# A change to a kernel

A Trainium2 kernel in raw Bass. Each change is traced through the code before it is run; then its result is given, and at the end why.

## The inputs

From the reference program:

~~~python
D_MODEL = 2048
BATCH = 1
SEQ = 256
DEPTH = 1
NSA_HEADS = 8
NSA_KV_HEADS = 2
NSA_GROUP = NSA_HEADS // NSA_KV_HEADS
HEAD_DIM = 128
NSA_DIM = NSA_HEADS * HEAD_DIM
NSA_KV_DIM = NSA_KV_HEADS * HEAD_DIM
CMP_BLOCK = 32
CMP_STRIDE = 16
SEL_BLOCK = 64
SEL_TOPK = 16
WINDOW = 512
WIN_Q_BLOCK = 128
SEL_Q_BLOCK = 64
ROPE_THETA = 10000.0
FORCE_SCORE = 1e9
DN_HEADS = 8
DN_HEAD_DIM = 128
DN_DIM = DN_HEADS * DN_HEAD_DIM
DN_CHUNK = 64
CONV_K = 4
D_FF = -(-(8 * D_MODEL) // (3 * 256)) * 256
NORM_EPS = 1e-6
NEG_INF = -1e30
IN_SPLITS = (NSA_DIM, 6 * NSA_KV_DIM, 3 * NSA_HEADS, 3 * DN_DIM, DN_DIM, DN_HEADS, DN_HEADS, 2 * D_MODEL)
N_IN = sum(IN_SPLITS)
D_MIX = D_MODEL
RWKV_HEAD = 64
RWKV_WIDTH = D_MIX // 2
RWKV_HEADS = RWKV_WIDTH // RWKV_HEAD
DECAY_LORA = 64
AAA_LORA = 64
GATE_LORA = 160
GN_EPS = 64e-5
QK_NOPE = 128
QK_ROPE = 64
V_HEAD = 128
MLA_WIDTH = D_MIX - RWKV_WIDTH
MLA_HEADS = MLA_WIDTH // V_HEAD
Q_LORA = 512
KV_LORA = 512
Q_BLOCK = 128
CONV_W = 3
def setup_inputs(seed=0):
    out = dict(first_inputs(seed))
    for name, value in second_inputs(seed + 1).items():
        if name != "x":
            out[name + "_2"] = value
    return out
def setup_inputs(seed=0):
    import zlib
    import numpy as np
    out = dict(_drawn_inputs(seed))
    spreads = {}
    factors = {'norm1_w': 3.36,
     'dn_norm_w': 6.308,
     'cmp_pe_k': 8.0,
     'cmp_pe_v': 8.0,
     'norm2_w': 3.164,
     'rwkv_w2_2': 30.72,
     'rwkv_k_k_2': 13.705,
     'rwkv_gn_w_2': 10.665,
     'rwkv_gn_b_2': 29.752,
     'mla_q_norm_g_2': 8.0,
     'mla_kv_norm_g_2': 5.349,
     'ffn_conv_b_2': 18.685,
     'rwkv_k_a_2': 2.95,
     'ffn_norm_g_2': 4.994}
    for name, (base, spread) in spreads.items():
        noise = np.random.default_rng([zlib.crc32(name.encode()), seed]).standard_normal(out[name].shape)
        drawn = base * np.exp(spread * noise) if base else spread * noise
        out[name] = jnp.asarray(drawn.astype(out[name].dtype))
    for name, factor in factors.items():
        out[name] = (out[name] * factor).astype(out[name].dtype)
    return out
~~~

## The kernel

This version passes the check below. Parts that the changes do not touch are left out, as marked.

~~~python
import itertools
from contextlib import ExitStack
import numpy as np
import concourse.bass as bass
from concourse import mybir
F32 = mybir.dt.float32
F32R = mybir.dt.float32r
I32 = mybir.dt.int32
ALU = mybir.AluOpType
ACT = mybir.ActivationFunctionType
AX = mybir.AxisListType
MUL, ADD, SUB, MAX = ALU.mult, ALU.add, ALU.subtract, ALU.max
SEQ = 256
# ... lines 14 to 24 left out
LOTS = [(0, 16), (16, 32), (32, 44)]
STREAMS = 2
OUT = [[0, 1, 2, 3], [8, 9, 10, 11, 12, 13, 14, 15, 4, 5, 6, 7]]
# ... lines 28 to 34 stand in the diff
       for lev in range(3, 7) for x in "ab"]
GATES = [("tr", ("PE", 0.57), ("ACT", 0.25)), ("act", ("ACT", 0.26, "exp"), ("DVE", 1.1)), ("exp", ("ACT", 1.83)), ("sp", ("DVE", 1.6)),
         ("cs", ("PE", 0.42), ("ACT", 0.15), ("DVE", 0.1)), ("kdf", ("ACT", 0.15, "exp"))]
DELTA = [("tanh", ("ACT", 1.4, "exp")), ("silu", ("DVE", 1.8)), ("sq", ("ACT", 0.96)), ("ss", ("PE", 1.75), ("ACT", 1.05, "sqrt")),
         ("rec0", ("DVE", 3.27)), ("rec1", ("DVE", 3.27)), ("nrm", ("DVE", 2.8)), ("gb", ("PE", 0.87), ("ACT", 0.52, "exp"), ("DVE", 1.2)),
         ("ge", ("ACT", 2.35, "exp")), ("kk", ("PE", 1.75), ("DVE", 1.63)), ("lt", ("PE", 0.45), ("+POOL", 2.2), ("ACT", 0.5)),
# ... lines 41 to 76 left out
def shaped(a, *dims):
    if len(dims) == 2:
        return a.rearrange("p (a b) -> p a b", a=dims[0])
    return a.rearrange("p (a b c) -> p a b c", a=dims[0], b=dims[1])
# ... lines 81 to 84 left out
class Count:
    def __init__(self, sem, known):
        self.sem, self.known, self.n, self.at = sem, known, 0, {}
    def inc(self, *name):
        self.n += 1
        if name:
            assert name not in self.at, name
            self.at[name] = self.n
        return 1
    def after(self, *name):
        return 1 if self.known is None else self.known[name]
    def also(self, *name):
        assert name not in self.at, name
        self.at[name] = self.n
    def last(self):
        return max(self.n, 1)
# ... lines 101 to 103 left out
    def take(self, *dims):
        size = 1
        for d in dims:
            size *= d
        a = self.ap[:, self.at:self.at + size]
        self.at += size
        assert self.at <= self.n, (self.at, self.n)
        return a if len(dims) == 1 else shaped(a, *dims)
class Unit:
    def __init__(self, kind, key, name, kt, bank):
        self.kind, self.key, self.name, self.kt, self.bank = kind, key, name, kt, bank
        self.parts = []
    def first(self):
        return self.parts[0][0]
    def end(self):
        return self.parts[-1][0]
# ... lines 120 to 122 left out
        self.ends, self.starts, self.mark = {}, {}, {}
# ... lines 124 to 135 left out
    def cols(self, kind, key, name, kt, cl, k0=0):
# ... lines 137 to 144 left out
def plan(banks):
# ... lines 146 to 148 left out
    def rows(kind, key, name, kt, cl, k0=0):
# ... lines 150 to 164 left out
    def dn(g, first=0, past=4):
# ... lines 166 to 212 left out
    def ffn(f, names):
# ... lines 214 to 220 left out
        def down(n):
# ... lines 222 to 233 left out
    last = list(range(RK0 + 256, RK0 + 288)) + [-1] * 32 + list(range(CQ0 + 1024, CQ0 + 1088))
# ... lines 235 to 245 left out
    uq = [list(range(192 * h, 192 * h + 128)) for h in range(8)]
# ... lines 247 to 273 left out
    def take(self, c=None, *name):
        b = self.banks[self.n % len(self.banks)]
        self.n += 1
        before = self.freed.get(b)
        self.freed[b] = (c, name)
        return b, before
# ... lines 280 to 299 left out
def arrange(main, sides):
    engines = list(main)
    free, at, given = {e: 0.0 for e in engines}, {e: 0 for e in engines}, {}
# ... lines 303 to 327 left out
    def tail(s, n):
        stack = [(s, n)]
        while stack:
            s_, n_ = stack[-1]
# ... lines 332 to 337 left out
            own = sum(c + LAG[x.strip("+")] for x, c, *_ in sides[s_][n_][1] if x[0] != "+")
# ... lines 339 to 351 left out
    def arm(s):
        n, t, of = chain[s]
        while n < len(sides[s]) and (n, -1) not in armed[s]:
            _, parts, needs = sides[s][n]
# ... lines 356 to 366 left out
    while left:
# ... lines 368 to 371 left out
        for e in engines:
# ... lines 373 to 382 left out
            if can:
                first = min(c[0] for c in can) + 0.02
# ... lines 385 to 387 left out
        assert best is not None, [(e, main[e][at[e]]) for e in engines if at[e] < len(main[e])]
# ... lines 389 to 395 left out
        free[e] = t + cost
# ... lines 397 to 402 left out
        name, parts, _ = sides[s][n]
        number += 1
        places[e][s].append(((place, number), name))
        start, last = behind(parts, i)
# ... lines 407 to 412 left out
        k, end = whole[s]
        end = max(end, free[e])
# ... lines 415 to 419 left out
def build(nc, known=None):
# ... lines 421 to 436 left out
    with ctx:
# ... lines 438 to 448 left out
        def count(name):
            counts[name] = Count(ctx.enter_context(nc.semaphore(name)), known and known[name])
            return counts[name]
# ... lines 452 to 454 left out
        xT_ = sb("xT", 16 * SEQ)
# ... lines 456 to 464 left out
        y_at = place[0]
        yT_ = sb("yT", 16 * SEQ)
        u_at = place[0]
        NU = (room - u_at) // 64 * 64
        U_ = sb("U", NU)
        hr = sb("hr", 32 * SEQ, F32R, at=h_at)
        yur = sb("yur", 16 * SEQ + NU, F32R, at=y_at)
        def split_tiles(at, n):
            return shaped(yur[:, at - y_at:at - y_at + n * SEQ], n, SEQ)
        ps = [ctx.enter_context(nc.psum_tensor(f"ps{i}", [128, 512], F32)) for i in range(8)]
        used, hi, lo = count("s_used"), count("s_hi"), count("s_lo")
        mpe, mact, mdve, mpool = count("s_main_pe"), count("s_main_act"), count("s_main_dve"), count("s_main_pool")
# ... lines 477 to 480 left out
        lact, ldve = count("s_lora_act"), count("s_lora_dve")
# ... lines 482 to 496 left out
        xT = shaped(xT_[:, :], 16, SEQ)
        hx, hxr = [shaped(a[:, :], 16, 2, SEQ) for a in (hx_, hr)]
        hhF, hlF, hh, hl = hx[:, :, 0, :], hx[:, :, 1, :], hxr[:, :, 0, :], hxr[:, :, 1, :]
        axr = shaped(yur[:, u_at - y_at + 256:u_at - y_at + 256 + 64 * SEQ], 32, 2, SEQ)
# ... lines 501 to 511 left out
        ar = Arena(U_[:, :], NU)
        rtmp = ar.take(SEQ)
        mark1 = ar.at
        qT = ar.take(8, SEQ)
        ksT, kwT = ar.take(2, SEQ), ar.take(2, SEQ)
        vs, vw = ar.take(2, 256), ar.take(2, 256)
# ... lines 518 to 525 left out
        ar.at = at0
# ... lines 527 to 546 left out
        sg = [rtmp, ar.take(SEQ)]
        ar.at = mark1
        mixT = ar.take(16, SEQ)
# ... lines 550 to 556 stand in the diff
        ar.at = mark1 + 64 * SEQ
        tb = ar.take(4, SEQ)
        gp = ar.take(4, 258)
        cb = ar.take(4, SEQ)
        ub = ar.take(4, SEQ)
        ar.at = (ar.at + 31) // 16 * 16
        sqs, acc = ar.take(2, 512), ar.take(512)
        ar.at = mark1
# ... lines 565 to 577 left out
        for _ in range(STREAMS):
# ... lines 579 to 582 left out
            end = ar.at
# ... lines 584 to 599 left out
        y_high = [[yh_at[k // 8] + SEQ * (k % 8) for k in range(16)],
# ... lines 601 to 627 left out
        for name, first, count_, branches in (("nsa", [("nsa", len(sides["nsa"]))], 12, 3),
                                              ("mla", [("mla", 7)], 4, 1)):
# ... lines 630 to 670 left out
        for x, t, of in (("uv", 0, [("rw0", 2 * len(RECUR) + taken), ("rw1", len(RECUR))]),
# ... lines 672 to 674 left out
            halves_at.setdefault(mark[x] + {0: 0, 2: 1, 4: -1, 6: 0}[t], []).append((1, t, of))
        halved = {mark[x]: (mark[x] - 1, 0) for x in ("up0", "up1", "out1")}
        halved[mark["out0"]] = mark["uv"] + 1, 0
        halved[mark["out1"] + 1] = mark["out1"], 2
        for g in range(2, 4):
            needs[units[index[("dn", g, 0, 0)]].first()] = [("cv", 3 * (g - 2) + 3)]
# ... lines 681 to 690 stand in the diff
        for u in units:
            before[u.i] = last.get(u.bank)
            last[u.bank] = u.i
        for m, (name, _, kt, cl) in enumerate(blocks):
            if len(cl) == 128 and name not in WHOLE or name.startswith("cmp"):
                cost = [TILE33 if name in WHOLE else TILE] * kt
# ... lines 697 to 700 left out
            starts, ends = p.starts.get(m, []), p.ends.get(m, [])
            for k, c in enumerate(cost):
                first = [u for u in starts if u.parts[0][3] // 128 * kt == k or len(cost) == 1]
                of = [("lo", m)] if k == 0 and m in order and m >= AHEAD else []
                of += [("parts", halved[m][0])] if m in halved and k == halved[m][1] else []
                of += (needs.get(m, []) if k == 0 else []) + [("free", before[u.i]) for u in first if before[u.i] is not None]
                gives = [("used", m)] if k == len(cost) - 1 else []
                gives += [("end", u.i) for u in ends if k == len(cost) - 1 or len(ends) == 2 and u is ends[0] and k == kt - 1]
# ... lines 709 to 716 stand in the diff
                if sums_x(u):
                    work["DVE"].append((m - 0.75, JOIN, [("end", u.i)], [("free", u.i)]))
                    work["ACT"].append((m - 0.75, 0.0, [], []))
# ... lines 720 to 731 stand in the diff
            n = blocks[x][2] * len(blocks[x][3]) / BLK if split_too else 0.0
            hold = 0.65 * len(halves_at.get(m, []))
            of = [("used", x - RING)] if split_too and x >= RING else []
            of += [("used", split_[order[x] - HIGH])] if split_too and order[x] >= HIGH else []
            work["ACT"].append((m, HIGHS * n + 0.8 * hold, of + [k for h in halves_at.get(m, []) for k in h[2]], [("hi", x)]))
# ... lines 737 to 750 left out
        FIRSTS = {ends[0].i for ends in p.ends.values() if len(ends) == 2}
        SUMS = {index[("dn", 0, 0, 1)]: "norm1", index[("gate", 1, 0)]: "norm2", index[("lora", 0)]: "attn_g",
                index[("gate", 2, 0)]: "ffn_g"}
        def summed_in(u):
            if u.kind == "wo":
                return "norm2"
            if u.kind == "down" and u.key[1] == 2:
                return ("attn_g", "final_g")[u.key[0] - 1]
            return "ffn_g" if u.kind == "wout" and u.key[0] == 1 else ""
        def raw_of(q):
            return ws[q % STREAMS]["raw"][q // STREAMS % 2]
        def place_of(u):
            key = u.key
            if u.kind == "gate":
                return gp[:, key[1] % 4, 2:258] if key[0] == 2 else cb[:, key[1] % 4, :]
            if u.kind == "fup":
# ... lines 767 to 774 stand in the diff
                g, n, h = key
                return zr[g % 2][:, h, :] if n == 3 else raw[g % 2][:, 2 * n + h, 3:259]
            if u.kind in ("q", "kc", "vc", "ks", "kw"):
                return {"q": qT, "kc": kcT, "vc": vcT, "ks": ksT, "kw": kwT}[u.kind][:, key[0], :]
            if u.kind == "lora":
                return lraw[:, key[0], 1:257]
            if u.kind == "rw":
                return raw_of(key[0])[:, key[1], 1:257]
            if u.kind == "lat":
                return (cqT, ckvT)[key[0] // 4][:, key[0] % 4, :]
            assert u.kind in ("uq", "uk"), u.kind
            return (flat if u.kind == "uq" else kn)[:, key[0], :]
        def normed(u):
# ... lines 788 to 797 stand in the diff
            def mm(out, l, r, start, stop):
                return e.matmul(out, l, r, start=start, stop=stop)
            def tr(out, i):
                return e.transpose(out, i, ident)
            def sums(tag):
# ... lines 803 to 808 left out
                        i = mm(ps[7][:, 0:SEQ], ones, a, n == 0, n == 3)
                else:
                    for c in (0, SEQ)[:2 if tag == "attn_g" else 1]:
# ... lines 812 to 826 stand in the diff
                    return split_tiles(y_high[u.kind == "wout"][t], 1)[:, 0, :], yl[:, t, :]
                if u.kind == "wo":
                    return mixh[:, k, :], mixl[:, k, :]
                if u.kind == "down":
                    at = 16 * (u.key[1] % 2) + k
                    return ah[:, at, :], al[:, at, :]
                if u.kind == "uq":
                    return cqT[:, k, :], None
                if u.kind in ("uk", "uv"):
                    return ckvT[:, k, :], None
                return hh[:, k, :], hl[:, k, :]
            def ready(u, k):
# ... lines 839 to 846 left out
                elif u.kind == "wout" and u.key[1] == 0 and k % 2 == 0:
                    e.wait_ge(mdve.sem, mdve.after("yl", 1, OUT[u.key[0]][k]))
# ... lines 849 to 852 left out
            def main():
                e.wait_ge(s_c0, 16)
                last = {}
                for u in units:
                    prev = last.get(u.bank)
                    last[u.bank] = u
                    out = ps[u.bank]
                    for n, (m, k0, kt, off) in enumerate(u.parts):
# ... lines 861 to 864 left out
                                e.wait_ge(lo.sem, lo.after(m))
                            else:
                                e.wait_ge(s_ring[m % RING], 16 * (m // RING + 1))
# ... lines 868 to 874 stand in the diff
                        at = (m % RING) * BLK + off
                        g = (order[m] % HIGH) * BLK + off if m in order else 0
                        first, ends = n == 0, n == len(u.parts) - 1
                        if u.kind in ("vs", "vw", "uv"):
                            for i in range(2):
                                for k in range(kt):
# ... lines 881 to 889 left out
                                    wh = high[:, g + k * nc_:g + k * nc_ + 256]
# ... lines 891 to 893 left out
                        else:
                            for k in range(kt):
# ... lines 896 to 899 left out
                                start, stop = first and k == 0, ends and k == kt - 1
                                if m not in order:
                                    if u.kind in ("cmpkc", "cmpvc"):
                                        t = mm(out[0:33, 0:128], Bb[:, k0 + k, :], ring[:, w], start, stop)
                                    else:
# ... lines 905 to 915 stand in the diff
                        if off + 128 >= nc_ or u.kind in ("vs", "vw", "uv"):
                            t.then_inc(used.sem, used.inc(m))
                        else:
                            t.then_inc(mpe.sem, mpe.inc("first", u.i))
                    if u.i in SUMS:
                        sums(SUMS[u.i])
                e.wait_ge(mpool.sem, mpool.after("acc", "final_g", 14))
                e.wait_ge(mact.sem, mact.after("sq", "final_g", 15))
# ... lines 924 to 927 left out
                i.then_inc(mpe.sem, mpe.inc("sum", "final_g"))
# ... lines 929 to 931 left out
                i.then_inc(mpe.sem, mpe.inc("rows"))
# ... lines 933 to 970 left out
                def take(c, *name):
                    b, before = rota.take(c, *name)
                    if before is not None:
                        e.wait_ge(before[0].sem, before[0].after(*before[1]))
                    return b
# ... lines 976 to 1062 left out
            def nsa_first():
                take = turns(Rota([3]))
                def compress(key, w2, is_k):
                    b = take(ndve, "x", key)
                    e.wait_ge(mact.sem, mact.after("free", index[("cmp" + key,)]))
# ... lines 1068 to 1113 left out
                            e.wait_ge(mact.sem, mact.after("free", index[("vw",)]))
# ... lines 1115 to 1175 left out
                            e.wait_ge(vc_.sem, vc_.after("S", q))
# ... lines 1177 to 1203 left out
                            t.then_inc(pc.sem, pc.inc("S", q))
# ... lines 1205 to 1213 left out
            def mla_first():
# ... lines 1215 to 1225 left out
                e.wait_ge(mact.sem, mact.after("free", index[("uq", 11)]))
# ... lines 1227 to 1229 left out
                e.wait_ge(ldve.sem, ldve.after("kpe"))
                rope(kpe[:, 0:1, :], 2, 1)
                yield "rk"
            def mla(s):
                take = turns(Rota([(7, 2)[s]]))
                for n in range(s, 4, 2):
# ... lines 1236 to 1239 left out
                    if n == s:
                        e.wait_ge(adve.sem, adve.after("kpe"))
                        e.wait_ge(mact.sem, mact.after("free", index[("uk", 7)]))
# ... lines 1243 to 1259 left out
                    if n == s:
                        e.wait_ge(mact.sem, mact.after("free", index[("uv", 3)]))
# ... lines 1262 to 1273 left out
        def _(e):
            def copy(out, i, scale=1.0):
                return e.activation(out, i, ACT.Copy, scale=scale)
            def taken_in(tag, t):
                if tag == "final_g":
                    copy(flat[:, t, :], xT[:, t, :], scale=C(tag, t, t + 1)).then_inc(mact.sem, mact.inc("hh", tag, t))
                else:
                    copy(hh[:, t, :], xT[:, t, :], scale=C(tag, t, t + 1)).then_inc(mact.sem, mact.inc("hh", tag, t))
# ... lines 1282 to 1286 left out
                e.activation(sqs[:, t % 2, 0:SEQ], xT[:, t, :], ACT.Square).then_inc(mact.sem, mact.inc("sq", tag, t))
            def root(tag, before=None):
                e.wait_ge(mpe.sem, mpe.after("sum", tag))
# ... lines 1290 to 1293 left out
            def high_of_y(block_, t):
# ... lines 1295 to 1299 left out
                else:
# ... lines 1301 to 1304 left out
                    elif t == 2:
                        e.wait_ge(adve.sem, adve.after("kpe"))
                    else:
                        for s in range(STREAMS):
                            e.wait_ge(rpe[s].sem, rpe[s].after("lw", 6 + s))
# ... lines 1310 to 1316 stand in the diff
                    return
                if u.i in FIRSTS:
                    e.wait_ge(mpe.sem, mpe.after("first", u.i))
                else:
                    e.wait_ge(used.sem, used.after(u.end()))
                if u.kind in ("vs", "vw"):
                    e.wait_ge(gact.sem, gact.after("rcol"))
                    for i in range(2):
                        c = copy((vs if u.kind == "vs" else vw)[:, i, :], ps[u.bank][:, SEQ * i:SEQ * i + SEQ], scale=rcol[:, i:i + 1])
                        c.then_inc(mact.sem, mact.inc("free", u.i) if i else mact.inc())
                    return
                if u.kind == "uv":
                    a = key[0]
                    copy(vm[:, :, 256 * a:256 * a + 256], shaped(ps[u.bank][:, :], 2, SEQ)).then_inc(mact.sem, mact.inc("free", u.i))
                    return
                if u.kind in ("cmpkc", "cmpvc"):
                    if u.kind == "cmpvc":
                        e.wait_ge(npe.sem, npe.after("x", "kc"))
                    copy(hidT[0:33, :], ps[u.bank][0:33, 0:128]).then_inc(mact.sem, mact.inc("free", u.i))
                    return
                if u.kind == "gate":
                    f, t = key
                    if t >= 4:
                        e.wait_ge(mdve.sem, mdve.after("tb", f, t - 4))
# ... lines 1341 to 1346 left out
                elif u.kind == "mg":
                    t = key[0] * 16 + key[1]
                    if t >= 4:
# ... lines 1350 to 1359 stand in the diff
                        c, name = (ddve, ("zz", g - 2)) if n == 3 else (cdve, ("conv", 2, g - 2))
                        e.wait_ge(c.sem, c.after(*name))
                elif u.kind == "q" and key[0] == 7:
                    e.wait_ge(gpe.sem, gpe.after("gl"))
                elif u.kind == "lora":
                    e.wait_ge(mpool.sem, mpool.after("pads"))
                elif u.kind == "rw":
                    q, j = key
                    if q >= 2 * STREAMS:
                        e.wait_ge(rpe[q % STREAMS].sem, rpe[q % STREAMS].after("rows", q - 2 * STREAMS))
                    else:
# ... lines 1371 to 1377 stand in the diff
                    e.wait_ge(mdve.sem, mdve.after("free", u.i))
                    taken_in(summed_in(u), key[-1])
                elif u.kind == "gate" and key[0] == 1:
                    tanh_of(u)
                elif u.kind == "mg":
                    t = key[0] * 16 + key[1]
                    e.wait_ge(mpool.sem, mpool.after("sc", u.i))
                    e.activation(sg[t % 4], sg[t % 4], ACT.Tanh, scale=0.5).then_inc(mact.sem, mact.inc("sig", t))
                elif u.kind == "up" and key[0] == 1:
                    e.wait_ge(mdve.sem, mdve.after("m", key[1]))
                    copy(mixh[:, key[1], :], mixT[:, key[1], :]).then_inc(mact.sem, mact.inc("mixh", key[1]))
            def evac2(u):
                if u.kind == "gate" and u.key[0] == 2:
                    tanh_of(u)
                elif u.kind == "fup":
# ... lines 1393 to 1395 left out
                    copy(ah[:, at, :], alF[:, at, :]).then_inc(mact.sem, mact.inc("ah", f, t))
# ... lines 1397 to 1404 left out
            def split(m):
# ... lines 1406 to 1411 left out
                if k >= HIGH:
                    e.wait_ge(used.sem, used.after(split_[k - HIGH]))
                copy(high[:, g:g + n], ring[:, o:o + n]).then_inc(hi.sem, hi.inc(m))
            def main():
                e.wait_ge(s_c0, 16)
                copy(sg[1][:, 0:1], C("eps")).then_inc(mact.sem, mact.inc())
                for i, (a, n) in enumerate(FIRST):
                    e.wait_ge(s_x[i], 16)
                    for t in range(a, a + n):
                        copy(hh[:, t, :], xT[:, t, :], scale=C("norm1", t, t + 1)).then_inc(mact.sem, mact.inc("hh", "norm1", t))
# ... lines 1422 to 1455 left out
                e.wait_ge(mpe.sem, mpe.after("sum", "final_g"))
                e.activation(rcol, ps[7][:, 0:2], ACT.Sqrt, scale=1.0 / DM, bias=C("eps")).then_inc(mact.sem, mact.inc("rt", "final_g"))
            def gates():
                e.wait_ge(gpe.sem, gpe.after("gl"))
                e.wait_ge(s_cst, 16)
                copy(gl, shaped(ps[4][:, 0:256], 2, 128)[:, :, 0:40]).then_inc(gact.sem, gact.inc("gl"))
                copy(rcol, ps[4][:, 256:258]).then_inc(gact.sem, gact.inc("rcol"))
# ... lines 1463 to 1468 left out
                e.activation(sp2, sp2, ACT.Exp).then_inc(gact.sem, gact.inc("exp"))
                e.activation(ea, C("a_log"), ACT.Exp).then_inc(gact.sem, gact.inc("ea"))
                e.wait_ge(gact.sem, gact.after("exp"))
# ... lines 1472 to 1475 left out
                copy(gc16, ps[3][:, 0:16]).then_inc(gact.sem, gact.inc("gct"))
                copy(ngc.rearrange("p a b -> p (a b)"), ps[3][:, 0:16], scale=-1.0).then_inc(gact.sem, gact.inc("ngc"))
# ... lines 1478 to 1481 left out
            def deltanet():
# ... lines 1483 to 1486 left out
                for g in range(4):
# ... lines 1488 to 1518 left out
                    copy(LTm, shaped(ps[b][:, :], 4, 128)).then_inc(dact.sem, dact.inc("lt", g))
# ... lines 1520 to 1522 left out
                    copy(Vr, shaped(ps[b][:, :], 4, 128)).then_inc(dact.sem, dact.inc("vr", g))
# ... lines 1524 to 1530 left out
                    copy(vn[:, :, 0, :], shaped(ps[b][:, 0:256], 2, 128)).then_inc(dact.sem, dact.inc("vn0", g))
# ... lines 1532 to 1534 left out
                    copy(Sd, shaped(ps[b][:, 0:256], 2, 128)).then_inc(dact.sem, dact.inc("sd", g))
# ... lines 1536 to 1591 left out
            def lora():
                e.wait_ge(ldve.sem, ldve.after("head1"))
# ... lines 1594 to 1596 left out
            def trig():
                e.wait_ge(ldve.sem, ldve.after("sin"))
                e.activation(sin2, sin2, ACT.Sin).then_inc(lact.sem, lact.inc("sin"))
                yield "sin1"
                e.wait_ge(ldve.sem, ldve.after("cos"))
                e.activation(cos2, cos2, ACT.Sin).then_inc(lact.sem, lact.inc("cos"))
                yield "cos1"
            def rwkv(s):
# ... lines 1605 to 1612 left out
                for q in range(s, 8, STREAMS):
# ... lines 1614 to 1618 left out
                    else:
                        e.wait_ge(ldve.sem, ldve.after("k_a"))
# ... lines 1621 to 1627 left out
                    copy(w["g"], ps[b][:, 0:256]).then_inc(ac.sem, ac.inc("g", q))
# ... lines 1629 to 1631 left out
                    copy(KK, k, scale=C("k_k", q, q + 1)).then_inc(ac.sem, ac.inc("kk1", q))
# ... lines 1633 to 1650 left out
                    copy(Br, ps[b][:, 256:384]).then_inc(ac.sem, ac.inc("br", q))
                    copy(Kr, ps[b][:, 384:512]).then_inc(ac.sem, ac.inc("kr", q))
# ... lines 1653 to 1655 left out
                    for c in range(2):
                        b, _ = rota.take()
                        e.wait_ge(pc.sem, pc.after("G", c, q))
                        copy(G, ps[b][:, 0:128]).then_inc(ac.sem, ac.inc("G", c, q))
# ... lines 1660 to 1663 left out
                            e.wait_ge(pc.sem, pc.after("S", q))
# ... lines 1665 to 1671 left out
                        copy(yc[:, 128 * c:128 * c + 128], ps[b][:, 0:128]).then_inc(ac.sem, ac.inc("yc", c, q))
# ... lines 1673 to 1690 left out
            def mla(s):
                bank = (7, 2)[s]
                for n in range(s, 4, 2):
# ... lines 1694 to 1699 left out
                    for j in range(i + 1):
# ... lines 1701 to 1703 left out
                        copy(PTm[j], shaped(ps[bank][:, :], 4, 128)).then_inc(aact.sem, aact.inc("pt", n, j))
# ... lines 1705 to 1716 left out
        def _(e):
            def tt(out, a, b, op):
                return e.tensor_tensor(out, a, b, op)
# ... lines 1720 to 1723 left out
            def stt(out, a, s, b, op0, op1):
                return e.scalar_tensor_tensor(out=out, in0=a, scalar=s, in1=b, op0=op0, op1=op1)
            def low_of(tag, t):
                e.wait_ge(mact.sem, mact.after("hh", tag, t))
                stt(hl[:, t, :], xT[:, t, :], C(tag, t, t + 1), hh[:, t, :], MUL, SUB).then_inc(mdve.sem, mdve.inc("hl", tag, t))
# ... lines 1729 to 1735 left out
                    e.wait_ge(mdve.sem, mdve.last())
                    tt(rs, rs, ps[7][:, SEQ:2 * SEQ], MUL).then_inc(mdve.sem, mdve.inc("m2"))
            def low_of_y(block_, t):
# ... lines 1739 to 1786 stand in the diff
                if tag not in ("", "final_g") and key[-1] < 15:
                    low_of(tag, key[-1])
                elif u.kind == "gate" and key[0] == 1:
                    tb_of(u)
                elif u.kind == "gate":
# ... lines 1792 to 1797 left out
                    stt(o, g[:, 1:257], w[1], o, MUL, ADD).then_inc(mdve.sem, mdve.inc())
                    e.wait_ge(mdve.sem, mdve.last())
                    stt(o, g[:, 2:258], w[2], o, MUL, ADD).then_inc(mdve.sem, mdve.inc("conv", t))
                elif u.kind == "fup":
                    f, t = key
                    at = t % 32 if t < 32 else t - 32
                    e.wait_ge(mpool.sem, mpool.after("sc", u.i))
                    stt(alF[:, at, :], tb[:, t % 4, :], 0.5, ub[:, t % 4, :], MUL, MUL).then_inc(mdve.sem, mdve.inc("v", f, t))
                elif u.kind == "up" and key[0] == 1:
                    t = key[1]
                    e.wait_ge(mact.sem, mact.after("mixh", t))
                    tt(mixl[:, t, :], mixT[:, t, :], mixh[:, t, :], SUB).then_inc(mdve.sem, mdve.inc("mixl", t))
            def evac2(u):
# ... lines 1811 to 1817 left out
            def tb_of(u):
                f, t = u.key
                e.wait_ge(mact.sem, mact.after("tanh", u.i))
                stt(tb[:, t % 4, :], tb[:, t % 4, :], 1.0, cb[:, t % 4, :], ADD, MUL).then_inc(mdve.sem, mdve.inc("tb", f, t))
# ... lines 1822 to 1828 left out
            def main():
# ... lines 1830 to 1858 left out
                e.wait_ge(mact.sem, mact.after("rt", "final_g"))
                e.reciprocal(rcol, rcol).then_inc(mdve.sem, mdve.inc("rcol"))
                e.wait_ge(mpe.sem, mpe.after("rows"))
                for k in range(0, 16, 2):
                    e.wait_ge(mact.sem, mact.after("hh", "final_g", 15))
                    tt(flat[:, k:k + 2, :], flat[:, k:k + 2, :], rep(ps[7][:, SEQ:2 * SEQ], 2), MUL).then_inc(mdve.sem, mdve.inc("o", k))
            def gates():
# ... lines 1866 to 1884 left out
                stt(gdec, sp1, -1.0, rep(ea, 2), MUL, MUL).then_inc(gdve.sem, gdve.inc("gdec"))
# ... lines 1886 to 1961 left out
            def deltanet():
                rota = Rota([5, 6, 7])
                for g in range(4):
# ... lines 1965 to 1968 left out
                    stt(cv, tm, 1.0, cv, ADD, MUL).then_inc(ddve.sem, ddve.inc("silu", g))
# ... lines 1970 to 2055 left out
                        e.wait_ge(mact.sem, mact.after("free", index[("cmpkc",)]))
# ... lines 2057 to 2140 left out
            def scaled():
# ... lines 2142 to 2173 left out
            def lora():
# ... lines 2175 to 2177 left out
                for j in range(3):
                    e.wait_ge(ldve.sem, ldve.n - 2)
                    stt(lh[:, j, :], lh[:, j, :], C("mu", 24 + j, 25 + j), lraw[:, j, 1:257], MUL, ADD)\
                        .then_inc(ldve.sem, ldve.inc())
                e.wait_ge(ldve.sem, ldve.last())
                ts1(lh[:, 3, :], lh[:, 0, :], C("head", 1, 2), MUL).then_inc(ldve.sem, ldve.inc("head1"))
                for name in ("w0", "a0", "k_a"):
                    ts1(C(name), C(name), 0.5, MUL).then_inc(ldve.sem, ldve.inc("k_a") if name == "k_a" else ldve.inc())
                for a in (0, 64):
                    e.tensor_copy(kpe[a:a + 64, 0, :], lraw[64:128, 2, 1:257]).then_inc(ldve.sem, ldve.inc("kpe") if a else ldve.inc())
                yield "lora1"
                e.wait_ge(lact.sem, lact.after("g"))
                ts(lh[:, 1:3, :], lh[:, 1:3, :], 0.5, 0.5, MUL, ADD).then_inc(ldve.sem, ldve.inc())
                ts1(lh[:, 0, :], lh[:, 0, :], C("head", 0, 1), MUL).then_inc(ldve.sem, ldve.inc("lora"))
                yield "lora2"
            def rwkv(s):
# ... lines 2194 to 2201 left out
                for q in range(s, 8, STREAMS):
# ... lines 2203 to 2221 left out
                    stt(A, A, 1.0, KK, ADD, MUL).then_inc(vc_.sem, vc_.inc())
# ... lines 2223 to 2227 left out
                    stt(LD, E, -1.0, LD, ADD, SUB).then_inc(vc_.sem, vc_.inc())
# ... lines 2229 to 2240 left out
                    stt(Bt, A, 0.5, LD, MUL, MUL).then_inc(vc_.sem, vc_.inc())
# ... lines 2242 to 2253 left out
                    for c in range(2):
# ... lines 2255 to 2257 left out
                        if c == 0:
                            b, _ = rota.take()
                            e.wait_ge(pc.sem, pc.after("S", q))
                            stt(S, ps[b][:, 0:128], em[:, 3:4], bones, MUL, MUL).then_inc(vc_.sem, vc_.inc("S", q))
# ... lines 2262 to 2271 left out
            def mla_first():
# ... lines 2273 to 2281 left out
                for c, src, gain in ((0, cqT, "qn"), (1, ckvT, "kvn")):
# ... lines 2283 to 2285 left out
                    tt(yT[:, 4:8, :], src, src, MUL).then_inc(adve.sem, adve.inc("sq", c))
# ... lines 2287 to 2303 left out
            def mla(s):
                scale = 192 ** -0.5
                bank = (7, 2)[s]
                for n in range(s, 4, 2):
# ... lines 2308 to 2312 left out
                    if n == 1:
                        e.wait_ge(used.sem, used.after(units[index[("uv", 3)]].end()))
# ... lines 2315 to 2333 left out
            weave(main(), [Side(n, places["DVE"][n], g) for n, g in (
                ("gates", gates()), ("cv", convs()), ("dn", deltanet()), ("nsa", nsa_first()), ("nsa0", nsa(0)), ("nsa1", nsa(1)),
                ("lora", lora()), ("trig", trig()), ("xs", scaled()), ("rw0", rwkv(0)), ("rw1", rwkv(1)), ("mla", mla_first()), ("mla0", mla(0)), ("mla1", mla(1)))])
        @block.gpsimd
        def _(e):
            def tt(out, a, b, op):
                return e.tensor_tensor(out, a, b, op)
# ... lines 2341 to 2347 stand in the diff
                    tt(d, d, rs, MUL).then_inc(mpool.sem, mpool.inc("sc", u.i))
                elif tag and 1 <= u.key[-1] < 15:
                    t = u.key[-1]
# ... lines 2351 to 2356 left out
            def main():
# ... lines 2358 to 2366 left out
                for m in range(M + 1):
# ... lines 2368 to 2378 left out
                    if m == mark["main2"]:
                        e.wait_ge(used.sem, used.after(m - 1))
                        e.memset(lraw[:, :, 0:1], 0.0).then_inc(mpool.sem, mpool.inc("pads"))
                    if m == mark["ffn2"]:
                        e.wait_ge(used.sem, used.after(m - 1))
# ... lines 2384 to 2446 left out
        def _(e):
            def load(m):
# ... lines 2449 to 2452 left out
                if m >= RING:
                    e.wait_ge(used.sem, used.after(m - RING))
# ... lines 2455 to 2463 left out
            for m in range(4, M):
                if m == mark["main2"] + RING - 1:
                    e.wait_ge(used.sem, used.after(mark["main2"] - 1))
# ... lines 2467 to 2485 left out
    I, J = i[:, None], i[None, :]
# ... lines 2487 to 2517 left out
    for name, key in (("norm1", "norm1_w"), ("norm2", "norm2_w"), ("normf", "norm_f_w"), ("attn_g", "attn_norm_g_2"),
                      ("ffn_g", "ffn_norm_g_2"), ("final_g", "final_norm_g_2"), ("w0", "rwkv_w0_2"),
                      ("a0", "rwkv_a0_2"), ("k_k", "rwkv_k_k_2"), ("k_a", "rwkv_k_a_2"), ("r_k", "rwkv_r_k_2"),
                      ("gn_w", "rwkv_gn_w_2"), ("gn_b", "rwkv_gn_b_2"), ("qn", "mla_q_norm_g_2"),
                      ("kvn", "mla_kv_norm_g_2"), ("conv2b", "ffn_conv_b_2"), ("dn_norm", "dn_norm_w"),
                      ("conv", "conv_w"), ("conv2", "ffn_conv_w_2")):
# ... lines 2524 to 2534 left out
def kernel(**inputs):
# ... lines 2536 to 2543 left out
    for name, k0, kt, cl in specs:
        src = inp[name].reshape(-1, inp[name].shape[-1])[128 * k0:128 * (k0 + kt)]
        n = len(cl)
        dst = w[at:at + 128 * kt * n].reshape(128, kt, n)
# ... lines 2548 to 2568 left out
~~~

## The check

Each version is built for the chip and then run in the instruction-level simulator with its race detector on. The run must end, and the outputs must be finite and agree with the reference within bounds. A version can fail by a data race, a semaphore race, a deadlock, NaN or inf, wrong values, a read of memory that it has not written, or a refusal by the build. The simulator fills memory that was never written with NaN and refuses most reads of bytes that still belong to an earlier tile. The race detector takes semaphore waits and drains, with what follows from them, as order. Queue order serves between TensorE's matmuls and transposes, except in the row-tile case below; on another engine it does not order a compute instruction's write after an earlier compute instruction's read, whatever the distance. It also counts as data races, when nothing orders them, two engines on one PSUM bank and 32-partition quadrant, reads included; two matmuls from different row tiles of one tiling mode into one bank and quadrant; and two Pool instructions in which different Q7 cores both read or both write the same 16 partitions, the cores being counted from each operand's start partition. A wait on an engine's compute instruction covers its earlier compute instructions. Most reads of SBUF or PSUM bytes last written under another tensor's name are refused, padding included.

## Change 1, to the kernel above

~~~diff
--- before.py
+++ after.py
@@ -28,7 +28,7 @@
 FIRST = [(0, 2), (2, 2), (4, 4), (8, 4), (12, 4)]
 LAG = {"PE": 0.23, "DVE": 0.12, "ACT": 0.14, "POOL": 0.12}
 LOAD = 1.28
-TILE, TILE4, TILE33, ROWS = 0.346, 0.432, 0.23, 0.70
+TILE, TILE4, TILE33, ROWS = 0.341, 0.432, 0.23, 0.70
 HIGHS, LOWS, COPY, JOIN, SCALE = 0.96, 1.145, 0.3, 0.34, 0.8
 INVERSE = [("blk", ("DVE", 2.17), ("PE", 0.25)), ("inv0", ("DVE", 4.4))] \
     + [(f"inv{lev}{x}", ("PE", 0.6 if (lev, x) == (6, "b") else 0.85), ("DVE", 0.34 if x == "a" or lev == 6 else 1.02 if lev == 5 else 1.09))
@@ -550,7 +550,6 @@
         mixh_at = u_at + ar.at
         ar.take(16 * SEQ)
         sg += [ar.take(SEQ), ar.take(SEQ)]
-        um = ar.take(2, SEQ)
         assert ar.at <= dn0
         mixl, mixh, yl = split_tiles(u_at + mark1, 16), split_tiles(mixh_at, 16), split_tiles(y_at, 16)
         yh_at = [mixh_at, u_at + dn0]
@@ -681,10 +680,12 @@
             needs[units[index[("dn", g, 3, 0)]].first()] = [("dn", (g - 2) * len(names) + names.index("z") + 1)]
         for q in range(2 * STREAMS, 8):
             needs[units[index[("rw", q, 0)]].first()] = [(f"rw{q % STREAMS}", (q // STREAMS - 2) * len(RECUR) + taken)]
-        def one_half(u):
-            return u.kind in ("cmpkc", "cmpvc", "vs", "vw", "uv", "uq", "uk")
         def sums_x(u):
             return u.kind in ("wo", "down", "wout")
+        def by_vector(u):
+            return sums_x(u) or u.kind == "up"
+        def scaled_later(u):
+            return not by_vector(u) and u.kind not in ("cmpkc", "cmpvc", "vs", "vw", "uv", "uq", "uk")
         work = {"PE": [], "ACT": [], "DVE": [], "POOL": []}
         last = {}
         before = {}
@@ -709,8 +710,9 @@
                 work["PE"].append((m + k / len(cost), c, of, gives))
         for m in range(M + 3):
             ends = p.ends.get(m - 1, [])
-            own = [u for u in ends if not sums_x(u)]
-            both_ = [u for u in ends if not one_half(u)]
+            own = [u for u in ends if not by_vector(u)]
+            then = [u for u in ends if by_vector(u)]
+            scaled = [u for u in ends if scaled_later(u)]
             later = [u.kind for u in p.ends.get(m - 2, [])]
             mixed = later.count("mg") > 0
             for u in ends[:-1]:
@@ -720,12 +722,12 @@
                 else:
                     work["ACT"].append((m - 0.75, COPY, [("end", u.i)], [("free", u.i), ("data", u.i)]))
                     work["DVE"].append((m - 0.75, 0.0, [], []))
-            own, then = [u for u in own if u in ends[-1:]], [u for u in both_ if u in ends[-1:]]
+            own, then = [u for u in own if u in ends[-1:]], [u for u in then if u in ends[-1:]]
             work["ACT"].append((m - 0.5, COPY * (len(own) + later.count("mg") + later.count("up")), [("end", u.i) for u in own] + [("data", u.i) for u in p.ends.get(m - 2, []) if u.kind == "mg"],
-                                [("free" if one_half(u) else "half", u.i) for u in own] + [("data", u.i) for u in own if one_half(u)], "exp" if mixed else None))
-            work["DVE"].append((m - 0.5, sum(JOIN if u.kind == "wout" else 2 * JOIN + 0.1 if sums_x(u) or u.kind == "up" else JOIN for u in then) + JOIN * later.count("up"),
-                                [("end" if sums_x(u) else "half", u.i) for u in then], [("free", u.i) for u in then]))
-            work["POOL"].append((m - 0.5, SCALE * len(both_), [("free", u.i) for u in both_], [("data", u.i) for u in both_]))
+                                [("free", u.i) for u in own] + [("data", u.i) for u in own if not scaled_later(u)], "exp" if mixed else None))
+            work["DVE"].append((m - 0.5, JOIN * (len(then) + later.count("up")),
+                                [("end", u.i) for u in then], [("free", u.i) for u in then]))
+            work["POOL"].append((m - 0.5, SCALE * len(scaled), [("free", u.i) for u in scaled], [("data", u.i) for u in scaled]))
             work["POOL"].append((m, 0.0, [("used", m - 1)] if 0 < m <= M else [], []))
             x = m + AHEAD
             split_too = x < M and x in order
@@ -767,8 +769,6 @@
                 return ub[:, key[1] % 4, :]
             if u.kind == "mg":
                 return sg[(key[0] * 16 + key[1]) % 4]
-            if u.kind == "up":
-                return um[:, key[1] % 2, :]
             if u.kind == "gates":
                 return qT[:, 7, :]
             if u.kind == "dn":
@@ -788,10 +788,6 @@
             return u.kind in ("gates", "dn", "q", "kc", "vc", "ks", "kw", "mg", "gate", "fup", "lora", "rw", "lat")
         rs_read = {"norm2": index[("mg", 1, 15)], "attn_g": index[("fup", 1, 43)], "ffn_g": index[("rw", 7, 2)],
                    "final_g": index[("fup", 2, 43)]}
-        def both(a, b):
-            a, b = min(a, b) - y_at, max(a, b) - y_at
-            x = min(a, b - a - SEQ)
-            return yur[:, a - x:2 * b - a - x].rearrange("p (t n) -> p t n", t=2)[:, :, x:x + SEQ]
         block = ctx.enter_context(nc.Block())
         @block.tensor
         def _(e):
@@ -812,15 +808,6 @@
                         mm(ps[7][:, c:c + SEQ], ones, acc[:, c:c + SEQ], True, False)
                         i = mm(ps[7][:, c:c + SEQ], ones, last[:, c:c + SEQ], False, True)
                 i.then_inc(mpe.sem, mpe.inc("sum", tag))
-            def halves(u, k):
-                if u.kind in ("up", "wout"):
-                    t = 8 * u.key[0] + k if u.kind == "up" else OUT[u.key[0]][k]
-                    return both(y_high[u.kind == "wout"][t], y_at + SEQ * t)
-                if u.kind == "wo":
-                    return both(mixh_at + SEQ * k, u_at + mark1 + SEQ * k)
-                if u.kind == "down":
-                    return axr[:, 16 * (u.key[1] % 2) + k, :, :]
-                return hxr[:, k, :, :]
             def moving(u, k):
                 if u.kind in ("up", "wout"):
                     t = 8 * u.key[0] + k if u.kind == "up" else OUT[u.key[0]][k]
@@ -868,7 +855,7 @@
                         else:
                             yield m + off / nc_
                         if n == 0 and prev is not None:
-                            c = mact if one_half(prev) else mdve
+                            c = mdve if by_vector(prev) else mact
                             e.wait_ge(c.sem, c.after("free", prev.i))
                         if n == 0 and u.kind in ("cmpkc", "cmpvc"):
                             e.wait_ge(ndve.sem, ndve.after("B", u.kind[3:]))
@@ -905,11 +892,8 @@
                                         t = mm(out[:, 0:SEQ], ring[:, w], moving(u, k0 + k)[0], start, stop)
                                     continue
                                 wh = high[:, g + k * nc_:g + k * nc_ + 128]
-                                if u.kind == "wout":
-                                    for n_, half in enumerate(moving(u, k0 + k)):
-                                        mm(out[:, 0:SEQ], wh, half, start and n_ == 0, False)
-                                else:
-                                    mm(shaped(out[:, :], 2, SEQ), wh, halves(u, k0 + k), start, False)
+                                for n_, half in enumerate(moving(u, k0 + k)):
+                                    mm(out[:, 0:SEQ], wh, half, start and n_ == 0, False)
                                 for j in (k, k - 1) if k % 2 else ():
                                     w = slice(at + j * nc_, at + j * nc_ + 128)
                                     t = mm(out[:, 0:SEQ], ringl[:, w], moving(u, k0 + j)[0], False, stop and j == k - 1)
@@ -1310,7 +1294,7 @@
                 copy(split_tiles(y_high[block_][t], 2), yT[:, t:t + 2, :]).then_inc(mact.sem, mact.inc("yh", block_, t))
             def evac0(u):
                 src, key = ps[u.bank][:, 0:SEQ], u.key
-                if u.kind in ("down", "wout", "wo"):
+                if by_vector(u):
                     if summed_in(u) and (u.kind == "wout" or key[-1] == 15):
                         e.wait_ge(mdve.sem, mdve.after("free", u.i))
                         taken_in(summed_in(u), key[-1])
@@ -1350,10 +1334,6 @@
                         e.wait_ge(mdve.sem, mdve.after("sg", t - 4))
                     elif t == 2:
                         e.wait_ge(nact.sem, nact.after("o", 3))
-                elif u.kind == "up":
-                    t = key[0] * 16 + key[1]
-                    if t >= 2:
-                        e.wait_ge(mdve.sem, mdve.after("sg", t - 2))
                 elif u.kind == "dn":
                     g, n, h = key
                     if g >= 2:
@@ -1371,7 +1351,7 @@
                         e.wait_ge(mpool.sem, mpool.after("pads2"))
                 elif u.kind == "lat" and key[0] in (0, 4):
                     e.wait_ge(ldve.sem, ldve.after("pos" if key[0] == 0 else "cos"))
-                copy(place_of(u), src).then_inc(mact.sem, mact.inc("free" if one_half(u) else "half", u.i))
+                copy(place_of(u), src).then_inc(mact.sem, mact.inc("free", u.i))
             def evac1(u):
                 key = u.key
                 if summed_in(u) and u.kind != "wout" and key[-1] < 15:
@@ -1739,48 +1719,37 @@
                 e.wait_ge(mact.sem, mact.after("yh", block_, t))
                 tt(yl[:, t:t + 2, :], yT[:, t:t + 2, :], split_tiles(y_high[block_][t], 2), SUB)\
                     .then_inc(mdve.sem, mdve.inc("yl", block_, t))
-            def rest(u, dst):
-                e.wait_ge(mact.sem, mact.after("half", u.i))
-                tt(dst, dst, ps[u.bank][:, SEQ:2 * SEQ], ADD).then_inc(mdve.sem, mdve.inc("free", u.i))
             def evac0(u):
-                key = u.key
-                if one_half(u):
+                if not by_vector(u):
                     return
+                key, src = u.key, ps[u.bank][:, 0:SEQ]
+                if u.i in FIRSTS:
+                    e.wait_ge(mpe.sem, mpe.after("first", u.i))
+                else:
+                    e.wait_ge(used.sem, used.after(u.end()))
                 if u.kind == "up":
                     part, t = key
                     s = sg[t % 4]
-                    rest(u, um[:, t % 2, :])
                     e.wait_ge(mact.sem, mact.after("sig", 16 * part + t))
-                    e.wait_ge(mdve.sem, mdve.last())
                     if part == 0:
-                        stt(mixT[:, t, :], s, 1.0, um[:, t % 2, :], ADD, MUL).then_inc(mdve.sem, mdve.inc("sg", t))
+                        stt(mixT[:, t, :], s, 1.0, src, ADD, MUL).then_inc(mdve.sem, mdve.inc("free", u.i))
+                        mdve.also("sg", t)
                     else:
-                        stt(s, s, 1.0, um[:, t % 2, :], ADD, MUL).then_inc(mdve.sem, mdve.inc())
+                        stt(s, s, 1.0, src, ADD, MUL).then_inc(mdve.sem, mdve.inc("free", u.i))
                         e.wait_ge(mdve.sem, mdve.last())
                         tt(mixT[:, t, :], mixT[:, t, :], s, ADD).then_inc(mdve.sem, mdve.inc("m", t))
                         mdve.also("sg", 16 + t)
-                elif u.kind in ("wo", "down", "wout"):
-                    x = xT[:, key[-1], :]
-                    if u.i in FIRSTS:
-                        e.wait_ge(mpe.sem, mpe.after("first", u.i))
-                    else:
-                        e.wait_ge(used.sem, used.after(u.end()))
-                    if u.kind == "wout" and key[0] == 0:
-                        e.wait_ge(ldve.sem, ldve.after("xs", key[1]))
-                    parts = 1 if u.kind == "wout" else 2
-                    for j in range(parts):
-                        src = ps[u.bank][:, SEQ * j:SEQ * j + SEQ]
-                        if u.kind == "wo":
-                            i = stt(x, src, 0.5, x, MUL, ADD)
-                        else:
-                            i = tt(x, x, src, ADD)
-                        i.then_inc(mdve.sem, mdve.inc("free", u.i) if j == parts - 1 else mdve.inc())
-                        if j < parts - 1:
-                            e.wait_ge(mdve.sem, mdve.last())
-                    if summed_in(u) not in ("", "final_g") and key[-1] == 15:
-                        low_of(summed_in(u), 15)
+                    return
+                x = xT[:, key[-1], :]
+                if u.kind == "wout" and key[0] == 0:
+                    e.wait_ge(ldve.sem, ldve.after("xs", key[1]))
+                if u.kind == "wo":
+                    i = stt(x, src, 0.5, x, MUL, ADD)
                 else:
-                    rest(u, place_of(u))
+                    i = tt(x, x, src, ADD)
+                i.then_inc(mdve.sem, mdve.inc("free", u.i))
+                if summed_in(u) not in ("", "final_g") and key[-1] == 15:
+                    low_of(summed_in(u), 15)
             def evac1(u):
                 key = u.key
                 tag = summed_in(u)
@@ -2341,7 +2310,7 @@
             def evac0(u):
                 tag = summed_in(u)
                 if normed(u):
-                    e.wait_ge(mdve.sem, mdve.after("free", u.i))
+                    e.wait_ge(mact.sem, mact.after("free", u.i))
                     if u.i in NORMS:
                         e.wait_ge(mdve.sem, mdve.after("rs", NORMS[u.i]))
                     d = place_of(u)
~~~

### Trace

1. The hunks, in order.
- `TILE` 0.346 to 0.341: a cost in the `arrange` model.
- `um = ar.take(2, SEQ)` removed: the arena pointer ends 512 elements lower.
- `one_half` replaced by `by_vector` (wo, down, wout, up) and `scaled_later`.
- The `work` lists: ACT gives `("free", u.i)` for its own units, DVE for `by_vector` units, POOL handles `scaled`.
- `place_of` loses "up".
- `both` and `halves` removed.
- PE bank wait: `mdve if by_vector(prev) else mact`.
- Split matmuls: high, low and `ringl` products all go to `out[:, 0:SEQ]`.
- ACT `evac0`: early return for `by_vector`; the "up" wait removed; the copy increments `"free"`.
- DVE `evac0`: `rest` removed; "up" reads PSUM directly; wo, down and wout read one half.
- POOL `evac0` waits on `mact` "free".

2. Arena. `mixh_at` and the two `sg` tiles are taken before the removed line, and `ar.at = mark1 + 64 * SEQ` resets the pointer afterwards. `yh_at` uses `mixh_at` and `dn0`, both unchanged. `assert ar.at <= dn0` gets easier. No address moves.

3. Matmul accumulation. For a one-part unit at k=0, `start` is true: `mm(out[:, 0:SEQ], wh, hh, True, False)`, then `hl` with `start and n_ == 0` false. At k=1 both halves run without start, then `ringl` for j=1 and j=0. At the last k of the last part, the j = k - 1 matmul carries `stop`. Is there a second start inside the group? Only n_=0 of k=0 of the first part has it. The Trainium skill, "PSUM — Partial Sum Buffer", states that a first matmul clears the bits of its bank and overwrites, and later ones add where the bit is set. Columns 0:256 therefore hold wh·hi + wh·lo + wl·hi. Before, columns 0:256 held wh·hi + wl·hi, columns 256:512 held wh·lo, and DVE added them. The sum is the same.

4. Do `moving` operands match the removed `halves`? "up": `y_high[0][t]` and `yl[:, t, :]`, where `yl = split_tiles(y_at, 16)`, against `both(y_high[..][t], y_at + SEQ * t)`. "wo": `mixh` at `mixh_at`, `mixl` at `u_at + mark1`, the same two addresses. Default: `hh`, `hl` are `hxr[:, :, 0, :]` and `hxr[:, :, 1, :]`. "down": `ah`, `al` at index `16 * (key[1] % 2) + k`; their definitions are left out, and ACT writes `ah` by that name in `evac2`. All are views of `hr` or `yur`, the F32R tensors that `halves` also read, so names and bytes are unchanged. The `None` of "uq" and "uk": those kinds were `one_half` and had no case in `halves`, so they take the `m not in order` path that reads `moving(...)[0]`. No `None` reaches `mm`.

5. Who increments `"free"` for each kind? ACT's final copy now does it for gate, fup, mg, gates, dn, q, kc, vc, ks, kw, lora, rw, lat, uq and uk; vs, vw, uv and cmp have their own lines. DVE does it for wo, down, wout and up. PE's choice `mdve if by_vector(prev) else mact` matches both sets. Printed waits on `mact.after("free", ...)` name cmp, vw, uq, uk, uv: all on `mact`. Waits on `mdve.after("free", u.i)` in ACT `evac0` and `evac1` sit under `summed_in(u)`, which is non-empty only for wo, down and wout: all on `mdve`. For "up", `summed_in` returns "", so ACT returns with no wait. Every name resolves.

6. Bank sharing. For ACT-owned units only ACT reads `ps[u.bank]`, after `used.after(u.end())` or `mpe "first"`; the next unit on that bank waits on that copy's increment. For `by_vector` units only DVE reads. The former ACT-then-DVE pair on one bank is gone. PE cannot restart the bank until the one reader completes.

7. Consumers of `place_of(u)`. Which kinds went through `rest`? All that were neither `one_half` nor wo/down/wout/up: gates, dn, q, kc, vc, ks, kw, mg, gate, fup, lora, rw, lat. That list equals `normed(u)`. POOL now waits `mact.after("free", u.i)`, then `tt(d, d, rs, MUL)` increments `"sc"`. Printed consumers wait on `"sc"`: the mg Tanh, the fup `stt`. The old POOL wait on `mdve` also covered earlier DVE work. Does `rs` lose its order? `e.wait_ge(mdve.sem, mdve.after("rs", NORMS[u.i]))` remains for the first unit of each norm, and a wait holds the later POOL instructions too. Earlier DVE readers of `d` are ordered by ACT's own waits before the copy (`"tb"` f, t-4; `"sg"` t-4; `"zz"`/`"conv"` g-2), and POOL follows the copy. The side streams' waits on these tiles are left out.

8. The "up" path by hand. Part 0, t=0: DVE waits for PE, then `mact "sig" 0`, reads `sg[0]` and PSUM, writes `mixT[:, 0, :]`, and one increment carries both `"free"` and `"sg" 0`. ACT's mg copy for t=4 writes `sg[0]` after `mdve.after("sg", 0)`. Part 1, t=0: index 16, `sg[0]`; `stt(s, s, 1.0, src, ADD, MUL)` after `"sig" 16`, then `e.wait_ge(mdve.sem, mdve.last())`, then the add into `mixT[:, 0, :]`. That wait covers the part-0 write of `mixT` as well. Last trip, t=15: index 31, `sg[3]`, `"m" 15` releases ACT's `mixh` copy. The `stt` has one PSUM tensor input, inside the limit of one that the same PSUM page gives for VectorE.

9. Removed waits of "up". ACT's `"sg" t-2` wait protected only `um`. The removed `mdve.last()` wait ordered the `um` add before its read; it also ordered earlier DVE work before the first write to `mixT[:, t, :]`. Does that write overtake an earlier user of the bytes at `mark1`, where `qT`, `ksT` and the rest lay? From t=2 on, `"sig" t` follows ACT's copy that waited `nact "o" 3`. For t=0 and 1, the "up" matmuls read `yl` and `y_high`, which DVE and ACT form after the attention outputs, and DVE waits on those matmuls. Earlier readers of `qT` precede that chain. The `ready` waits that carry it are left out.

10. The x updates. wo at t=0: one `stt(x, src, 0.5, x, MUL, ADD)`, 0.5 times the full sum, equal to two half adds. It increments `"free"`, which ACT waits on before `taken_in`; at t=15 `low_of` waits `mact "hh"`. For "down", lots 0, 1, 2 update the same `xT[:, t, :]` at least sixteen units apart. Is the read ordered after the earlier lot's write, with the in-unit `mdve.last()` gone? A unit's first matmul waits on the `"free"` of the previous unit on its bank, `mdve`'s where DVE read that unit; with a few banks one such `mdve` wait, at or before this unit, is for unit t of the earlier lot or a later one and so covers it; DVE waits on this unit's matmuls. The chain holds if the bank period is at most 16, and there are 8 banks.

11. Schedule model. Every "free" and "data" key that was given is still given by one engine; "half" has neither giver nor taker. The `m - 0.75` entries for `ends[:-1]` test `sums_x`, so an "up" unit there is costed on ACT while DVE runs it, but "free" is still given once. The changed costs move side work among the `weave` slots. Could that form a cycle? The model's needs now mirror the real waits: PE on "free", POOL on ACT's "free", DVE on "end". The removed waits only thin the graph. `arrange` is mostly left out.

12. Weighing. No printed line shows a missing name, a second start, a shared bank or an unwritten read. The riskiest new access is DVE's direct PSUM read in "up", closed by the `used`/`"first"` wait before it and by PE's `mdve "free"` wait after it. What remains possible is an order once implied by `rest` in a left-out side stream, or a reordering from the new costs. The forecast is a pass.

Verdict before the run: it passes the check (chance of passing: 77 in 100).

### Result

The version failed with a data race.

~~~text
RaceCondition: Single-core race (core 0)
READ(U_57) without proper synchronization with prior op WRITE(U_57) which is DVE instruction #851, but this READ is only synchronized with DVE instructions through #850.
Prior Instruction I-31187 : DVE TensorScalarPtr wait:S[s_main_act]>=204 out=[dt.float32@U_57_set+16640:[[22912, 128], [1, 256]]] in=[dt.float32@U_57_set+16640:[[22912, 128], [1, 256]], 1, dt.float32@U_57_set+18696:[[22912, 128], [1, 256]]] op0=AluOpType.add reverse0=False op1=AluOpType.mult reverse1=False apply_transpose=False is_tensor_scalar_addr=False is_scalar_tensor_tensor=True is_tensor_tensor_scan=False negate_second_output=False  update:S[s_main_dve]++1
Current Instruction I-31199 : DVE TensorScalarPtr wait:S[s_main_pool]>=104 out=[dt.float32@U_57_set+512:[[22912, 128], [1, 256]]] in=[dt.float32@U_57_set+16640:[[22912, 128], [1, 256]], 0.5, dt.float32@U_57_set+19720:[[22912, 128], [1, 256]]] op0=AluOpType.mult reverse0=False op1=AluOpType.mult reverse1=False apply_transpose=False is_tensor_scalar_addr=False is_scalar_tensor_tensor=True is_tensor_tensor_scan=False negate_second_output=False  update:S[s_main_dve]++1
~~~

## Trying a fix

The prior write, DVE #851 (`s_main_act` >= 204), is `tb_of`: add 1, multiply, in place on `tb` slot 0 at 16640, with `cb` at 18696. The current read, I-31199, is the "fup" `stt` in `evac1`: `tb` times 0.5 times `ub` at 19720, into `alF` at 512, after only `s_main_pool` >= 104. Before the change, `rest` ran on DVE after `tb_of` and gave `mdve` "free"; POOL waited on it before "sc", so "sc" carried `tb` along. The changed POOL line waits on ACT's "free", which at most covers DVE through #850. A repair can make the reader wait for its own `tb` value. At the `stt` that holds for both values of `f`, and POOL keeps ACT's "free". In the other printed `stt`s, `tb_of` waits on "tanh" and "up" on "sig".

~~~diff
--- before.py
+++ after.py
@@ -1772,4 +1772,5 @@
                     at = t % 32 if t < 32 else t - 32
                     e.wait_ge(mpool.sem, mpool.after("sc", u.i))
+                    e.wait_ge(mdve.sem, mdve.after("tb", f, t))
                     stt(alF[:, at, :], tb[:, t % 4, :], 0.5, ub[:, t % 4, :], MUL, MUL).then_inc(mdve.sem, mdve.inc("v", f, t))
                 elif u.kind == "up" and key[0] == 1:
~~~

The count named ("tb", f, t) is given by the write that the `stt` consumes, so the read of slot `t % 4` is ordered for both FFNs. That write must already precede the `stt` in DVE's queue for the values to be right, so the wait cannot deadlock, and it adds no increment or space. The risk is a second order that `rest` supplied in a left-out side stream or in the later layer, which this race hid. A pass is likelier than not. Chance of passing: 77 in 100.

The patched version passed the check.

The pass confirms that the missing order was the reader's wait on `("tb", f, t)`. The patch cures the fault and keeps all of the change; the patched version was not run on a chip. "`rest` ran on DVE after `tb_of`" guesses at the left-out evac loop. "In the other printed `stt`s" names only two: `low_of`, for one, also has an `stt`, behind `mact.after("hh", tag, t)`.

## Why change 1 failed

The check's rules decide: semaphore waits give order, a wait on an engine's compute instruction covers its earlier compute instructions, and DVE's queue does not replace one here. POOL's old wait on DVE's `"free"` likely protected the read.

The Trainium skill, "VectorE: DVE Perf Modes", measures stale same-engine reads without a semaphore; one intervening DVE op removes them. Whether one lies between this pair is not printed, so harm on a chip is possible, and no chip run tested it.

The trace in hindsight. Step 7 went wrong. It saw the loss, "The old POOL wait on `mdve` also covered earlier DVE work", but tested it only for `rs` and for earlier readers of `d`. It accepted "Printed consumers wait on `"sc"`: the mg Tanh, the fup `stt`" as if `ub` were that instruction's only input. In the failing version the only printed wait on `"tb"` is ACT's, for `t - 4`, which does not cover write t. Listing both inputs with their writers would have shown a DVE read after a DVE write, with no wait on the printed path that covers that write. Its sentence on `rest` is false too: "up" also went through it, by `rest(u, um[:, t % 2, :])`, but this is not the fault.

Step 12 placed the remaining risk "in a left-out side stream"; it stood in the printed `evac1`. Step 11's "The removed waits only thin the graph" holds for deadlock, but that thinning is the fault. Step 11's first sentence is false for "data": POOL gave that key for every unit in `both_`, which held wo, down, wout and up, and `scaled` leaves those kinds out. The patched version has the same lines and passed, so this is not the fault. The counts in steps 1 and 8 (512 elements; index 16 to `sg[0]`, 31 to `sg[3]`) recount correctly.

To carry over. When a raw Bass change moves a wait from one engine's semaphore to another's, follow every instruction downstream of that wait and check each of its inputs, not only the intended one, for a writer that the old semaphore covered, and its output for such a reader or writer. A DVE read of an earlier DVE write needs such a path too.
